# A change to a kernel

A Trainium2 kernel in raw Bass. Each change is traced through the code before it is run; then its result is given, and at the end why.

## The inputs

From the reference program:

~~~python
D_MODEL = 1024
BATCH = 1
SEQ = 1024
DEPTH = 1
MEM_LEN = 256
MIX_WIDTH = D_MODEL
FOX_HEADS = 8
FOX_HEAD_DIM = (MIX_WIDTH // 2) // FOX_HEADS
FOX_WIDTH = FOX_HEADS * FOX_HEAD_DIM
GDN_HEADS = 4
GDN_HEAD_DIM = (MIX_WIDTH // 2) // GDN_HEADS
GDN_WIDTH = GDN_HEADS * GDN_HEAD_DIM
CONV_WIDTH = 4
GDN_CHUNK = 64
Q_BLOCK = 128
XATTN_HEADS = 4
XATTN_HEAD_DIM = 128
XATTN_WIDTH = XATTN_HEADS * XATTN_HEAD_DIM
D_FF = 4 * D_MODEL
EPS = 1e-6
NEG_INF = -1e30
IN_SIZES = [3 * FOX_WIDTH, FOX_HEADS, 3 * GDN_WIDTH, GDN_HEADS, GDN_HEADS, GDN_WIDTH]
IN_DIM = sum(IN_SIZES)
IN_OFFSETS = [int(o) for o in np.cumsum(IN_SIZES)[:-1]]
kernel_name = "hymba_fox_gdn_memxattn_block"
_drawn_inputs = setup_inputs
def setup_inputs(seed: int = 0) -> dict:
    key = jax.random.key(seed)
    ks = jax.random.split(key, 26)
    L = DEPTH
    f32 = jnp.float32
    def nrm(k, shape, scale):
        return jax.random.normal(k, shape, f32) * scale
    def gain(k, dim):
        return 1.0 + 0.02 * jax.random.normal(k, (L, dim), f32)
    dt = jnp.exp(jax.random.uniform(ks[10], (L, GDN_HEADS), f32,
                                    minval=np.log(0.001), maxval=np.log(0.1)))
    return {
        "x": nrm(ks[0], (BATCH, SEQ, D_MODEL), 1.0),
        "mem": nrm(ks[1], (BATCH, MEM_LEN, D_MODEL), 1.0),
        "norm_mix_g": gain(ks[2], D_MODEL),
        "w_in": nrm(ks[3], (L, D_MODEL, IN_DIM), D_MODEL ** -0.5),
        "fox_qnorm_g": gain(ks[4], FOX_HEAD_DIM),
        "fox_knorm_g": gain(ks[5], FOX_HEAD_DIM),
        "fox_f_bias": 2.0 + 0.5 * jax.random.normal(ks[6], (L, FOX_HEADS), f32),
        "fox_onorm_g": gain(ks[7], FOX_HEAD_DIM),
        "gdn_conv_w": nrm(ks[8], (L, CONV_WIDTH, 3 * GDN_WIDTH), CONV_WIDTH ** -0.5),
        "gdn_A_log": jnp.log(jax.random.uniform(ks[9], (L, GDN_HEADS), f32, minval=1.0, maxval=16.0)),
        "gdn_dt_bias": dt + jnp.log(-jnp.expm1(-dt)),
        "gdn_onorm_g": gain(ks[11], GDN_HEAD_DIM),
        "w_out": nrm(ks[12], (L, MIX_WIDTH, D_MODEL), MIX_WIDTH ** -0.5),
        "norm_xattn_g": gain(ks[13], D_MODEL),
        "mem_norm_g": gain(ks[14], D_MODEL),
        "w_cq": nrm(ks[15], (L, D_MODEL, XATTN_WIDTH), D_MODEL ** -0.5),
        "w_ckv": nrm(ks[16], (L, D_MODEL, 2 * XATTN_WIDTH), D_MODEL ** -0.5),
        "xattn_qnorm_g": gain(ks[17], XATTN_HEAD_DIM),
        "xattn_knorm_g": gain(ks[18], XATTN_HEAD_DIM),
        "w_co": nrm(ks[19], (L, XATTN_WIDTH, D_MODEL), XATTN_WIDTH ** -0.5),
        "norm_mlp_g": gain(ks[20], D_MODEL),
        "w_mlp1": nrm(ks[21], (L, D_MODEL, D_FF), D_MODEL ** -0.5),
        "w_mlp2": nrm(ks[22], (L, D_FF, D_MODEL), D_FF ** -0.5),
    }
def setup_inputs(seed=0):
    import zlib
    import numpy as np
    out = dict(_drawn_inputs(seed))
    spreads = {}
    factors = {'fox_qnorm_g': 6.38,
     'fox_knorm_g': 5.479,
     'fox_onorm_g': 4.646,
     'gdn_onorm_g': 7.529,
     'norm_xattn_g': 8.0,
     'mem_norm_g': 8.0,
     'xattn_qnorm_g': 8.0,
     'xattn_knorm_g': 8.0,
     'norm_mlp_g': 10.775}
    for name, (base, spread) in spreads.items():
        noise = np.random.default_rng([zlib.crc32(name.encode()), seed]).standard_normal(out[name].shape)
        drawn = base * np.exp(spread * noise) if base else spread * noise
        out[name] = __import__('jax').numpy.asarray(drawn.astype(out[name].dtype))
    for name, factor in factors.items():
        out[name] = (out[name] * factor).astype(out[name].dtype)
    return out
~~~

## The kernel

This version passes the check below. Parts that the changes do not touch are left out, as marked.

~~~python
import math
from contextlib import ExitStack
import concourse.bass as bass
from concourse import mybir
F32 = mybir.dt.float32
F32R = mybir.dt.float32r
BF16 = mybir.dt.bfloat16
ALU = mybir.AluOpType
ACT = mybir.ActivationFunctionType
AX = mybir.AxisListType
P = 128
D = 1024
S = 1024
KT = D // P
NT = S // P
HALF = 512
FH, FD = 8, 64
GH, GD = 4, 128
XH, XD = 4, 128
MEM = 256
# ... lines 21 to 26 stand in the diff
STEPS = GH
CONV = 4
LEVELS = 7
GK, GQ, GV, FQ, FK, FV, GZ = range(7)
STEP_TILES = 7
OUT_TILES, CK_TILES, CV_TILES, CQ_TILES, CO_TILES = KT, XH, XH, XH, KT // 2
FF_GROUPS, FF_PER = 8, 4
W2_TILES = KT // 2
T_MIX = 0
T_OUT = T_MIX + STEPS * STEP_TILES
T_CK = T_OUT + OUT_TILES
T_CV = T_CK + CK_TILES
T_CQ = T_CV + CV_TILES
T_CO = T_CQ + CQ_TILES
T_MLP = T_CO + CO_TILES
TILES = T_MLP + FF_GROUPS * (FF_PER + W2_TILES)
PHASES = [(T_MIX, STEPS, STEP_TILES), (T_OUT, (T_MLP - T_OUT) // 4, 4),
          (T_MLP, FF_GROUPS, FF_PER + W2_TILES)]
# ... lines 45 to 55 left out
def mixer_schedule():
# ... lines 57 to 60 left out
    main += [("proj", FQ, q) for q in range(4)]
# ... lines 62 to 83 left out
    for i, piece in enumerate(rest):
        out.append(piece)
# ... lines 86 to 95 left out
def build_layer(nc, xt, memt, wstream, wgate, consts, vecs, out):
    with ExitStack() as ctx:
# ... lines 98 to 101 left out
        raw = sb("raw", [P, 2, KT * P])
# ... lines 103 to 163 left out
        part_hi = tsb("part_hi", [P, FF_PER, S], F32R)
        part_lo = tsb("part_lo", [P, FF_PER, S], F32R)
        rms = tsb("rms", [P, S])
        tmp = tsb("tmp", [P, 2, S])
        kx = tsb("kx", [P, XH, MEM])
        vx = tsb("vx", [P, XH, MT, P])
        vh = tsb("vh", [P, 2, MT, P])
        mx = tsb("mx", [P, KT * MEM])
        kv = tsb("kv", [P, 2, XH * MEM])
# ... lines 173 to 184 left out
        w_split = sem("w_split")
        w_used = sem("w_used")
# ... lines 187 to 198 left out
        silu_done = sem("silu_done")
# ... lines 200 to 203 left out
        scores_ready, max_ready, probs_ready, turned, o_done, rl_ready, o_read = (
            sem(s) for s in ("scores_ready", "max_ready", "probs_ready", "turned", "o_done", "rl_ready", "o_read"))
        probT_by = [sem("probT_act"), sem("probT_dve")]
        o_sq, o_ss, o_ln, o_r, o_scaled, o_normed, o_turned, o_staged = (
            sem(s) for s in ("o_sq", "o_ss", "o_ln", "o_r", "o_scaled", "o_normed", "o_turned", "o_staged"))
        stored_f, stored_g = sem("stored_f"), sem("stored_g")
        g_full = {6: sem("g_full6"), 7: sem("g_full7")}
        g_empty = {6: sem("g_empty6"), 7: sem("g_empty7")}
# ... lines 212 to 221 left out
        xq_squared, xq_sums, xq_ln, xq_rms, xq_ready, xs_ready, xmax_ready, xe_ready, xr_ready = (
            sem(s) for s in ("xq_squared", "xq_sums", "xq_ln", "xq_rms", "xq_ready", "xs_ready", "xmax_ready",
                             "xe_ready", "xr_ready"))
        xp_ready, xp_turned, xpT_act, xpT_dve, xo_done, xo_hi, xo_lo, co_even, w2_even = (
            sem(s) for s in ("xp_ready", "xp_turned", "xpT_act", "xpT_dve", "xo_done", "xo_hi", "xo_lo", "co_even",
                             "w2_even"))
        ff_relu, ff_sq, ff_hi, ff_lo = (sem(s) for s in ("ff_relu", "ff_sq", "ff_hi", "ff_lo"))
        ff_used = sem("ff_used")
        stored = sem("stored")
        use = {}
        count = {6: 0, 7: 0}
        for piece in SCHEDULE:
            banks = {"k_in": [6], "k_out": [7, 6], "q_in": [7], "q_out": [6, 7], "v_in": [6],
                     "decay": [7], "kk": [6], "kq": [7], "t_first": [6], "lt": [7], "tlt": [6],
                     "tt": [7], "w": [6], "u": [7], "read": [6, 7], "write": [6],
                     "gdn_norm": [6, 7]}.get(piece[0], [])
            for b in banks:
                use[piece, b] = count[b]
                count[b] += 1
        for h in range(2):
            for c in range(4):
# ... lines 243 to 251 stand in the diff
            return ps[:, b:b + 2, :].rearrange("p b n -> p (b n)")
        def flat(ap):
            return ap.rearrange("p a b -> p (a b)")
        def evens(t, l):
            return t.rearrange("p c (n two s) -> p (c n) two s", two=2, s=2 ** l)[:, :, 0, :]
        def blocks(t, l):
            return t.rearrange("p c (n s) -> p (c n) s", s=2 ** l)
        def stream_slot(phase, m):
            return (m + (phase > 0)) % 2
        def loads(phase, it, m):
            slot = stream_slot(phase, m)
            if phase == 0:
                return (4 - slot) * it + m // 2 + 1
            base = (4 - slot) * STEPS + (0 if phase == 1 else (T_MLP - T_OUT) // 2)
            return base + PHASES[phase][2] // 2 * it + m // 2 + 1
        def copy_turned(eng, copy, i, u, g):
            c = TURNS[u, g]
# ... lines 269 to 275 stand in the diff
                src_ready(act, k)
                if k >= 3:
                    act.wait_ge(n_sum, 7 * q + k - 2)
                nc.scalar.activation(scratch(k) if k else acc, src(k), ACT.Square).then_inc(n_sq, 1)
            act.wait_ge(n_ps, q + 1)
            for b in range(0, n, HALF):
# ... lines 282 to 315 left out
        norm_mix = (0, S, lambda k: x[:, k, :], lambda eng, k: eng.wait_ge(x_loaded[k], 16), V_MIX,
# ... lines 317 to 321 left out
        norm_mem = (1, MEM, lambda k: mem_x[:, k, :], lambda eng, k: eng.wait_ge(mem_loaded, 16), V_MEM,
                    lambda k: hm_hi[:, k, :], lambda k: hm_lo[:, k, :], kv[:, 0, 0:MEM],
                    lambda k: kv[:, 1, MEM * (k % 2):MEM * (k % 2 + 1)], 6)
        def x_after_out(eng, k):
            eng.wait_ge(tail_read, 4 + k + 1)
        def x_after_cross(eng, k):
            eng.wait_ge(tail_read, 12 + k + 1)
# ... lines 329 to 334 left out
        def tail_tensor(pe, split_product):
            mm = nc.tensor.matmul
            def product(slot, w0, kts, pair, hi, lo, n=S, before=None):
                for b in range(0, n, HALF):
                    for j, k in enumerate(kts):
                        if before and b == 0:
                            before(k)
                        cols = slice(b, min(b + HALF, n))
                        op = split_product(ps[:, 2 * pair + b // HALF, 0:min(HALF, n)], slot, (k,),
                                           lambda k: hi[:, k, cols], lambda k: lo[:, k, cols], n,
                                           j == 0, j == len(kts) - 1, w0=w0 + j)
# ... lines 346 to 352 stand in the diff
                    op.then_inc(w_used, 1)
# ... lines 354 to 360 stand in the diff
                        before=(lambda k: pe.wait_ge(n_lo, KT + k + 1)) if hd == 0 else None).then_inc(w_used, 1)
            pe.wait_ge(kv_squared, 1)
            for b in range(2):
# ... lines 364 to 370 stand in the diff
            for hd in range(XH):
                for mt in range(MT):
                    n = hd * MT + mt
                    op = nc.tensor.transpose(ps[:, n // 4, P * (n % 4):P * (n % 4 + 1)],
                                             kv[:, 1, MEM * hd + P * mt:MEM * hd + P * (mt + 1)], ident)
            op.then_inc(vx_turned, 1)
            norm_pe(pe, 2, S, rms[:, :], 6)
            pe.wait_ge(vx_ready, 1)
# ... lines 379 to 386 stand in the diff
                    pe.wait_ge(xq_squared, it * 2 + j + 1)
# ... lines 388 to 403 stand in the diff
                                    kx[:, bass.ds(it * 2 + j, 1), :].rearrange("p a n -> p (a n)"), start=True, stop=True)
                        op.then_inc(xs_ready, 1)
                        pe.wait_ge(xp_ready, n + 1)
                        for mt in range(MT):
                            if n is not None and mt == 0 and j == 0 and g == 0:
                                pe.wait_ge(xq_ln, it * 4 + 4)
                            for t in range(4):
                                op = nc.tensor.transpose(ps[:, 6 + mt, P * t:P * (t + 1)], xp[:, t, P * mt:P * (mt + 1)],
# ... lines 412 to 427 stand in the diff
            norm_pe_wait(pe)
            norm_pe(pe, 3, S, rms[:, :], 6)
# ... lines 430 to 449 stand in the diff
        def tail_scalar(act):
            act.wait_ge(stored_f, 16 * STEPS)
            act.wait_ge(stored_g, 16 * STEPS)
            act.dma_start(mem_x, memt).then_inc(mem_loaded, 16)
            for k in range(KT):
                if k >= 2:
                    act.wait_ge(mixed_lo, k - 1)
                act.dma_start(tmp[:, k % 2, :], mixed[k]).then_inc(mixed_in[k % 2], 16)
                if k:
                    act.wait_ge(mixed_in[(k - 1) % 2], 16 * ((k - 1) // 2 + 1))
                    nc.scalar.copy(h_hi[:, k - 1, :], tmp[:, (k - 1) % 2, :]).then_inc(mixed_hi, 1)
            act.wait_ge(mixed_in[1], 16 * KT // 2)
            nc.scalar.copy(h_hi[:, KT - 1, :], tmp[:, (KT - 1) % 2, :]).then_inc(mixed_hi, 1)
            for k in range(KT):
# ... lines 464 to 470 stand in the diff
            for b in range(2):
                nc.scalar.activation(kv[:, 0, HALF * b:HALF * (b + 1)], ps[:, 2 * b + 1, :], ACT.Ln, bias=eps_t[:, :],
                                     scale=1.0 / XD).then_inc(kv_ln, 1)
# ... lines 474 to 496 stand in the diff
                    act.wait_ge(xq_ln, it * 4 + 2 * j + 2)
                    nc.scalar.activation(rms[:, :], rms[:, :], ACT.Exp, scale=-0.5).then_inc(xq_rms, 1)
                for j in range(2):
                    for g in range(2):
                        n = it * 4 + 2 * j + g
                        act.wait_ge(xmax_ready, n + 1)
                        for t in range(4):
                            op = nc.scalar.activation(xp[:, t, :], ps[:, 4 + t // 2, MEM * (t % 2):MEM * (t % 2 + 1)],
                                                      ACT.Exp, bias=xmax[:, t:t + 1], accum_out=xsum[:, t:t + 1])
                        op.then_inc(xe_ready, 1)
# ... lines 507 to 521 stand in the diff
                    nc.scalar.activation(t, t, ACT.Square).then_inc(ff_sq, 1)
        def tail_vector(dve):
            tt_ = nc.vector.tensor_tensor
            dve.wait_ge(stored_f, 16 * STEPS)
            dve.wait_ge(stored_g, 16 * STEPS)
            nc.vector.memset(xr[:, :], 0.0).then_inc(tail_read, 4)
            for k in range(KT):
                dve.wait_ge(mixed_hi, k + 1)
                tt_(h_lo[:, k, :], tmp[:, k % 2, :], h_hi[:, k, :].bitcast(F32), ALU.subtract).then_inc(mixed_lo, 1)
            for k in range(KT):
                dve.wait_ge(x_loaded[k], 32)
# ... lines 533 to 539 stand in the diff
            dve.wait_ge(kv_ln, 3)
            for hd in range(XH):
                tt_(kx[:, hd, :], ps[:, 2 * hd, 0:MEM], kv[:, 0, MEM * hd:MEM * (hd + 1)], ALU.mult).then_inc(kx_ready, 1)
            dve.wait_ge(vx_turned, 1)
            nc.vector.tensor_copy(vx[:, :, :, :].rearrange("p h m n -> p (h m n)"), bank2(0)).then_inc(vx_ready, 1)
            norm_add(dve, *norm_xat)
# ... lines 546 to 549 left out
            with dve.Fori(0, XH // 2) as it:
                for j in range(2):
                    dve.wait_ge(xq_rms, it * 2 + j + 1)
                    nc.vector.scalar_tensor_tensor(tmp[:, j, :], bank2(2 * j), gain_x[:, :], rms[:, :], ALU.mult,
                                                   ALU.mult).then_inc(xq_ready, 1)
                for j in range(2):
                    for g in range(2):
# ... lines 557 to 565 left out
                        nc.vector.tensor_copy(xpT[:, 1, :], ps[:, 7, :]).then_inc(xpT_dve, 1)
                        dve.wait_ge(xo_hi, n + 1)
                        cols = slice(HALF * g, HALF * (g + 1))
                        at = bass.ds(it * 2 + j, 1)
                        tt_(part_lo[:, at, cols].rearrange("p a n -> p (a n)"), ps[:, 4, :],
                            part_hi[:, at, cols].rearrange("p a n -> p (a n)").bitcast(F32), ALU.subtract
                            ).then_inc(xo_lo, 1)
# ... lines 573 to 579 stand in the diff
                    tt_(m, m, bank2(2 * j), ALU.add).then_inc(tail_read, 1)
            norm_add(dve, *norm_mlp)
            norm_apply(dve, *norm_mlp)
            with dve.Fori(0, FF_GROUPS) as it:
# ... lines 584 to 596 stand in the diff
                    tt_(x[:, j, :], x[:, j, :], bank2(2 * (j % 4)), ALU.add).then_inc(tail_read, 1)
        block = ctx.enter_context(nc.Block())
        @block.sync
        def _(sp):
            sp.dma_start(cst[:, :], consts).then_inc(consts_loaded, 16)
            sp.dma_start(vec[:, :], vecs).then_inc(consts_loaded, 16)
            for k in range(KT):
                sp.dma_start(x[:, k, :], xt[k]).then_inc(x_loaded[k], 16)
            sp.dma_start(gate_w[:, :, :], wgate).then_inc(gatew_loaded, 16)
            for phase, (first, turns, per) in enumerate(PHASES):
                with sp.Fori(0, turns) as it:
# ... lines 608 to 614 stand in the diff
                sp.wait_ge(tail_read, 12 + KT + (FF_GROUPS - 1) * KT + k + 1)
                sp.dma_start(out[k], x[:, k, :]).then_inc(stored, 16)
# ... lines 617 to 622 stand in the diff
            pool.wait_ge(gatew_rounded, 1)
            nc.gpsimd.tensor_tensor(gate_lo[:, :, :], gate_w[:, :, :], gate_hi[:, :, :].bitcast(F32),
                                    ALU.subtract).then_inc(gatew_split, 1)
            for phase, (first, turns, per) in enumerate(PHASES):
                with pool.Fori(0, turns) as it:
# ... lines 628 to 634 stand in the diff
                                                ALU.mult, ALU.mult).then_inc(w_rounded, 1)
                        pool.wait_ge(w_rounded, t + 1)
                        nc.gpsimd.tensor_tensor(flat(w_lo[:, slot, :, :]), raw[:, slot, :],
                                                flat(w_hi[:, slot, :, :]).bitcast(F32),
                                                ALU.subtract).then_inc(w_split, 1)
        @block.tensor
        def _(pe):
# ... lines 642 to 664 left out
            pe.wait_ge(gate_dve, 5)
            mm(ps[:, 3, 0:NT * (FH + GH)], tri, flat(glog[:, :, :]), start=True, stop=True)
            mm(ps[:, 4, 0:NT * (FH + GH)], ones, flat(glog[:, :, :]), start=True, stop=True).then_inc(cum_ps, 1)
            pe.wait_ge(cum_read, 2)
            pe.wait_ge(prepared, 1)
            with pe.Fori(0, STEPS) as i:
# ... lines 671 to 679 stand in the diff
                        cols = slice(HALF * b, HALF * (b + 1))
                        op = split_product(ps[:, 2 * (m % 2) + b, :], m % 2, (2 * q, 2 * q + 1),
                                           lambda k: h_hi[:, k, cols], lambda k: h_lo[:, k, cols], HALF,
                                           q == 0, q == 3, w0=2 * q)
                    if q == 3:
                        op.then_inc(w_used, 1)
# ... lines 686 to 692 stand in the diff
                        pe.wait_ge(qkT_copied, i * 4 + 2)
                    for n in range(NT):
                        op = nc.tensor.transpose(ps[:, 4 + n // 4, P * (n % 4):P * (n % 4 + 1)],
                                                 f_in[:, P * n:P * (n + 1)], ident)
                    op.then_inc(fox_turned, 1)
                def fox_out(t):
# ... lines 699 to 709 left out
                                                     qk_tok[:, t, n, hh, :], ident)
                        op.then_inc(qkT_turned, 1)
                def scores(u):
                    hh, n = divmod(u, NT)
                    b0 = 2 * (u % 2)
                    if u == 0:
# ... lines 716 to 722 stand in the diff
                        mm(ps[:, b0 + b, 0:w], qkT[0:QA, 0, hh, P * n:P * (n + 1)],
                           qkT[0:QA, 1, hh, HALF * b:HALF * b + w], start=True, stop=True)
                    mm(ps[:, b0 + n // 4, w - P:w], ident_b[:, :], neg_b[:, 0, :], start=False, stop=True,
                       skip_group_check=True).then_inc(scores_ready, 1)
                def turn(u):
                    pe.wait_ge(probs_ready, i * 16 + u + 1)
# ... lines 729 to 738 left out
                def values(u):
# ... lines 740 to 746 left out
                    op.then_inc(o_done, 1)
# ... lines 748 to 757 left out
                def turn4(piece, b, src):
                    pe.wait_ge(g_empty[b], free(i, piece, b))
                    for c in range(4):
                        op = nc.tensor.transpose(ps[:, b, P * c:P * (c + 1)], src(c), ident)
                    op.then_inc(g_full[b], 1)
                def times4(piece, b, lhs, rhs, n):
                    pe.wait_ge(g_empty[b], free(i, piece, b))
                    for c in range(4):
                        op = mm(ps[:, b, n * c:n * (c + 1)], lhs(c), rhs(c), start=True, stop=True)
                    op.then_inc(g_full[b], 1)
# ... lines 768 to 774 stand in the diff
                    turn4(("k_out", h), 7, chunk(stage[:, 1, :]))
# ... lines 776 to 782 stand in the diff
                    turn4(("q_out", h), 6, chunk(stage[:, 1, :]))
# ... lines 784 to 790 stand in the diff
                    pe.wait_ge(g_empty[7], free(i, piece, 7))
                    pe.wait_ge(g_tri, i * 2 + h + 1)
                    mm(ps[:, 7, :], ones, decay, start=True, stop=True)
                    for c in range(4):
                        op = mm(ps[:, 7, P * c:P * (c + 1)], ident_b[:, :], neg_b[:, 1, :], start=False,
                                stop=True, skip_group_check=True)
                    op.then_inc(g_full[7], 1)
                def kk(h):
                    pe.wait_ge(g_empty[7], empty(i, ("k_out", h), 7))
                    pe.wait_ge(g_empty[6], empty(i, ("k_out", h), 6))
                    times4(("kk", h), 6, chunk(kT), chunk(kbT), P)
                def kq(h):
                    pe.wait_ge(g_empty[6], empty(i, ("q_out", h), 6))
# ... lines 804 to 807 left out
                def lt_(h, l):
                    before = ("t_first", h) if l == 1 else ("tlt", h, l - 1)
                    pe.wait_ge(g_empty[6], empty(i, before, 6))
# ... lines 811 to 813 left out
                def tlt(h, l):
                    if l > 1:
                        pe.wait_ge(g_empty[7], empty(i, ("tt", h, l - 1), 7))
                    pe.wait_ge(g_empty[7], empty(i, ("lt", h, l), 7))
                    times4(("tlt", h, l), 6, lambda c: tmT[:, c, :], lambda c: lt_t[:, c, :], P // 2)
                def tt(h, l):
                    pe.wait_ge(g_empty[6], empty(i, ("tlt", h, l), 6))
                    turn4(("tt", h, l), 7, lambda c: tm[:, c, :])
                def w_(h):
                    pe.wait_ge(g_empty[7], empty(i, ("tt", h, LEVELS - 1), 7))
                    pe.wait_ge(g_tok, i * 8 + 4 * h + 2)
                    times4(("w", h), 6, chunk(kbe), lambda c: tmT[:, c, :], P)
                def u_(h):
                    pe.wait_ge(g_empty[6], empty(i, ("v_in", h), 6))
                    times4(("u", h), 7, lambda c: tmT[:, c, :], chunk(vb), P)
                def read(h, c):
                    piece = ("read", h, c)
                    if c == 0:
                        pe.wait_ge(g_empty[6], empty(i, ("w", h), 6))
                        pe.wait_ge(g_empty[7], empty(i, ("q_out", h), 7))
                    pe.wait_ge(g_empty[6], free(i, piece, 6))
                    mm(ps[:, 6, 0:P], stage[:, 0, P * c:P * (c + 1)], state[:, :], start=True, stop=True
                       ).then_inc(g_full[6], 1)
                    pe.wait_ge(g_empty[7], free(i, piece, 7))
                    mm(ps[:, 7, 0:P], state[:, :], qeT[:, P * c:P * (c + 1)], start=True, stop=False)
                def write(h, c):
                    pe.wait_ge(g_empty[6], empty(i, ("read", h, c), 6))
# ... lines 841 to 859 left out
        def _(act):
# ... lines 861 to 873 left out
                                 ).then_inc(gate_act, 1)
            act.wait_ge(gate_dve, 6)
            for kind, src in ((K_EG, cum), (K_EGL, tot), (K_EKD, glog)):
                nc.scalar.activation(gsc[:, kind, :, :], src[:, :, FH:].rearrange("p n g -> p g n"), ACT.Exp
                                     ).then_inc(gate_act, 1)
            with act.Fori(0, STEPS) as i:
# ... lines 880 to 903 stand in the diff
                    act.wait_ge(done_ss, n)
                    nc.scalar.activation(f_ln[:, :], f_ss[:, :], ACT.Ln, bias=eps_t[:, :], scale=scale).then_inc(done_ln, 1)
                    act.wait_ge(done_ln, n)
                    nc.scalar.activation(f_r[:, :], f_ln[:, :], ACT.Exp, scale=-0.5).then_inc(done_r, 1)
                def fox_in(t):
                    act.wait_ge(fox_turned, i * 3 + t + 1)
# ... lines 910 to 927 left out
                    nc.scalar.activation(probs[:, u % 2, 0:width], bank2(2 * (u % 2))[:, 0:width], ACT.Exp,
                                         bias=nmax[:, u % 2:u % 2 + 1]).then_inc(probs_ready, 1)
                    for g in range(u % NT // 4 + 1):
                        c = TURNS[u, g]
                        if c % 2 == 0:
                            copy_turned(act, nc.scalar.copy, i, u, g)
# ... lines 934 to 947 stand in the diff
                    nc.scalar.activation(g_ln[:, :], g_ss[:, :], ACT.Ln, bias=eps_t[:, :]).then_inc(g_lnd, 1)
                    act.wait_ge(g_lnd, n)
                def k_in(h):
                    act.wait_ge(g_full[6], full(i, ("k_in", h), 6))
                    nc.scalar.activation(stage[:, 0, :], ps[:, 6, :], ACT.Square).then_inc(g_sqd, 1)
                    rsqrt4(i * 4 + 2 * h + 1)
                    nc.scalar.activation(g_r[:, :], g_ln[:, :], ACT.Exp, scale=-0.5).then_inc(g_rd, 1)
                def q_in(h):
                    act.wait_ge(g_full[7], full(i, ("q_in", h), 7))
# ... lines 957 to 960 left out
                def copy_out(piece, b, dst):
                    act.wait_ge(g_full[b], full(i, piece, b))
# ... lines 963 to 969 left out
                def decay_(h):
                    act.wait_ge(g_full[7], full(i, ("decay", h), 7))
# ... lines 972 to 981 left out
                def write(h, c):
                    act.wait_ge(g_full[7], full(i, ("write", h, c), 7))
                    nc.scalar.copy(gq[:, HALF * h + P * c:HALF * h + P * (c + 1)], ps[:, 7, 0:P]).then_inc(g_empty[7], 1)
                def gdn_norm():
                    act.wait_ge(g_empty[7], free(i, ("gdn_norm",), 7))
                    nc.scalar.activation(gv, gq, ACT.Square).then_inc(gn_sq, 1)
                    for b in range(2):
                        act.wait_ge(g_full[6 + b], full(i, ("gdn_norm",), 6 + b))
# ... lines 990 to 999 stand in the diff
                        "tt": tt, "w": w_, "write": write, "gdn_norm": gdn_norm}
                for name, *args in SCHEDULE:
                    if name in step:
                        step[name](*args)
            tail_scalar(act)
        @block.vector
        def _(dve):
# ... lines 1007 to 1058 left out
            with dve.Fori(0, STEPS) as i:
# ... lines 1060 to 1066 left out
                def silu_rest(c, dst):
# ... lines 1068 to 1072 left out
                    tt_(dst, dst, den, ALU.mult).then_inc(silu_done, 1)
                def proj(m, q):
                    if q < 3 or m in (FQ, FK, FV):
                        return
                    dve.wait_ge(proj_read, i * STEP_TILES + m + 1)
# ... lines 1078 to 1110 left out
                    nc.vector.tensor_reduce(nmax[:, u % 2:u % 2 + 1], bank2(2 * (u % 2))[:, 0:width], AX.X, ALU.max,
                                            negate=True).then_inc(max_ready, 1)
                def turn(u):
                    for g in range(u % NT // 4 + 1):
                        if TURNS[u, g] % 2:
                            copy_turned(dve, nc.vector.tensor_copy, i, u, g)
# ... lines 1117 to 1123 stand in the diff
                def fox_norm():
                    o16 = tok16(o_tok[:, :, :, :])
                    dve.wait_ge(o_sq, i + 1)
                    nc.vector.tensor_reduce(f_ss[:, :], f_in[:, :].rearrange("p (n d) -> p n d", d=FD), AX.X, ALU.add
                                            ).then_inc(o_ss, 1)
                    dve.wait_ge(o_r, i + 1)
# ... lines 1130 to 1137 left out
                def k_in(h):
# ... lines 1139 to 1144 left out
                    dve.wait_ge(g_empty[6], empty(i, ("k_in", h), 6))
# ... lines 1146 to 1151 left out
                def q_in(h):
# ... lines 1153 to 1157 left out
                    dve.wait_ge(g_empty[7], empty(i, ("q_in", h), 7))
                    tt_(four(stage[:, 0, :]), four(stage[:, 1, :]), per_chunk(K_EG, h), ALU.mult).then_inc(g_tok, 1)
                def v_in(h):
                    dve.wait_ge(g_full[6], full(i, ("v_in", h), 6))
                    tt_(four(vb), four(ps[:, 6, :]), per_chunk(K_BETA, h), ALU.mult).then_inc(g_empty[6], 1)
                def kk(h):
                    dve.wait_ge(g_full[6], full(i, ("kk", h), 6))
                    dve.wait_ge(g_empty[7], empty(i, ("decay", h), 7))
                    tt_(flat(lt[:, :, :]), ps[:, 6, :], decay, ALU.mult).then_inc(g_empty[6], 1)
                    dve.wait_ge(g_empty[6], empty(i, ("kk", h), 6))
# ... lines 1168 to 1171 left out
                def kq(h):
                    dve.wait_ge(g_full[7], full(i, ("kq", h), 7))
                    tt_(decay, ps[:, 7, :], decay, ALU.mult).then_inc(g_empty[7], 1)
                def lt_(h, l):
                    dve.wait_ge(g_full[7], full(i, ("lt", h, l), 7))
# ... lines 1177 to 1179 left out
                def tlt(h, l):
                    dve.wait_ge(g_full[6], full(i, ("tlt", h, l), 6))
# ... lines 1182 to 1184 left out
                def u_(h):
                    dve.wait_ge(g_full[7], full(i, ("u", h), 7))
                    nc.vector.tensor_copy(flat(tm[:, :, :]), ps[:, 7, :]).then_inc(g_empty[7], 1)
                def read(h, c):
                    dve.wait_ge(g_full[6], full(i, ("read", h, c), 6))
                    if c == 0:
                        dve.wait_ge(g_empty[7], empty(i, ("u", h), 7))
                    tt_(vnew[:, :], tm[:, c, :], ps[:, 6, 0:P], ALU.subtract).then_inc(g_empty[6], 1)
                def write(h, c):
                    dve.wait_ge(g_full[6], full(i, ("write", h, c), 6))
# ... lines 1195 to 1228 left out
def kernel(**inputs):
# ... lines 1230 to 1247 left out
    for g in range(FF_GROUPS):
        stream += list(w1[FF_PER * g:FF_PER * (g + 1)]) + pairs(w2[FF_PER * P * g:FF_PER * P * (g + 1)])
# ... lines 1250 to 1271 left out
~~~

## The check

Each version is built for the chip and then run in the instruction-level simulator with its race detector on. The run must end, and the outputs must be finite and agree with the reference within bounds. A version can fail by a data race, a semaphore race, a deadlock, NaN or inf, wrong values, a read of memory that it has not written, or a refusal by the build. The simulator fills memory that was never written with NaN and refuses most reads of bytes that still belong to an earlier tile.

## Change 1, to the kernel above

~~~diff
--- before.py
+++ after.py
@@ -21,6 +21,7 @@
 MT = MEM // P
 DFF = 4 * D
 EPS = 1e-6
+ONE = 1
 NEG = -1e30
 GATES = FH + 2 * GH
 QA = FD + 2
@@ -243,9 +244,10 @@
                 use[("write", h, c), 7] = use[("read", h, c), 7]
         def full(i, piece, b):
             return i * count[b] + use[piece, b] + 1
-        empty = full
+        def empty(i, piece, b):
+            return ONE + i * count[b] + use[piece, b] + 1
         def free(i, piece, b):
-            return i * count[b] + use[piece, b]
+            return ONE + i * count[b] + use[piece, b]
         def bc(ap, n):
             return ap.unsqueeze(2).to_broadcast([P, ap.shape[1], n])
         def bank2(b):
@@ -269,7 +271,7 @@
             width = P * (min(4 * g + 4, u % NT + 1) - 4 * g)
             eng.wait_ge(turned, i * N_TURNS + c + 1)
             before = next((v for (v, w), d in TURNS.items() if d == c - 4), -1)
-            eng.wait_ge(o_done, i * 16 + before + 1)
+            eng.wait_ge(o_done, ONE + i * 16 + before + 1)
             copy(probsT[:, c % 4, 0:width], ps[:, 4 + c % 2, 0:width]).then_inc(probT_by[c % 2], 1)
         def norm_act(act, q, n, src, src_ready, gain, hi, lo, acc, scratch, bank):
             for k in range(KT):
@@ -346,7 +348,7 @@
                 return op
             with pe.Fori(0, OUT_TILES // 4) as it:
                 for j in range(4):
-                    pe.wait_ge(w_split, it * 4 + T_OUT + j + 1)
+                    pe.wait_ge(w_split, ONE + it * 4 + T_OUT + j + 1)
                     pe.wait_ge(tail_read, it * 4 + j + 1)
                     op = product(stream_slot(1, j), 0, range(KT), j, h_hi, h_lo,
                                  before=(lambda k: pe.wait_ge(mixed_lo, k + 1)) if j == 0 else None)
@@ -354,7 +356,7 @@
             pe.wait_ge(tail_read, 4 + OUT_TILES)
             norm_pe(pe, 1, MEM, kv[:, 0, 0:MEM], 6)
             for hd in range(XH):
-                pe.wait_ge(w_split, T_CK + hd + 1)
+                pe.wait_ge(w_split, ONE + T_CK + hd + 1)
                 if hd == 0:
                     pe.wait_ge(n_ln, 3)
                 product(stream_slot(1, hd), 0, range(KT), hd, hm_hi, hm_lo, MEM,
@@ -364,7 +366,7 @@
                 mm(ps[:, 2 * b + 1, :], ones, kv[:, 0, HALF * b:HALF * (b + 1)], start=True, stop=True
                    ).then_inc(kv_sums, 1)
             for hd in range(XH):
-                pe.wait_ge(w_split, T_CV + hd + 1)
+                pe.wait_ge(w_split, ONE + T_CV + hd + 1)
                 pe.wait_ge(kx_ready, hd + 1)
                 product(stream_slot(1, hd), 0, range(KT), hd, hm_hi, hm_lo, MEM).then_inc(w_used, 1)
             pe.wait_ge(vt_copied, XH)
@@ -379,8 +381,8 @@
             pe.wait_ge(n_ln, 5)
             with pe.Fori(0, XH // 2) as it:
                 for j in range(2):
-                    pe.wait_ge(w_split, it * 2 + T_CQ + j + 1)
-                    pe.wait_ge(xq_ready, it * 2)
+                    pe.wait_ge(w_split, ONE + it * 2 + T_CQ + j + 1)
+                    pe.wait_ge(xq_ready, ONE + it * 2)
                     product(stream_slot(1, j), 0, range(KT), j, h_hi, h_lo,
                             before=(lambda k: pe.wait_ge(n_lo, 2 * KT + k + 1)) if j == 0 else None).then_inc(w_used, 1)
                 for j in range(2):
@@ -388,16 +390,16 @@
                     if j:
                         pe.wait_ge(xq_ln, it * 4 + 2)
                     else:
-                        pe.wait_ge(xpT_act, it * 4)
-                        pe.wait_ge(xpT_dve, it * 4)
+                        pe.wait_ge(xpT_act, ONE + it * 4)
+                        pe.wait_ge(xpT_dve, ONE + it * 4)
                     for b in range(2):
                         mm(ps[:, 6 + b, :], ones, tmp[:, j, HALF * b:HALF * (b + 1)], start=True, stop=True
                            ).then_inc(xq_sums, 1)
                 for j in range(2):
-                    pe.wait_ge(xq_ready, it * 2 + j + 1)
+                    pe.wait_ge(xq_ready, ONE + it * 2 + j + 1)
                     for g in range(2):
                         n = it * 4 + 2 * j + g
-                        pe.wait_ge(xo_lo, n)
+                        pe.wait_ge(xo_lo, ONE + n)
                         for t in range(4):
                             q0 = HALF * g + P * t
                             op = mm(ps[:, 4 + t // 2, MEM * (t % 2):MEM * (t % 2 + 1)], tmp[:, j, q0:q0 + P],
@@ -412,16 +414,16 @@
                                                          ident)
                             op.then_inc(xp_turned, 1)
                         pe.wait_ge(vh_ready, it * 2 + j + 1)
-                        pe.wait_ge(xpT_act, n + 1)
-                        pe.wait_ge(xpT_dve, n + 1)
+                        pe.wait_ge(xpT_act, ONE + n + 1)
+                        pe.wait_ge(xpT_dve, ONE + n + 1)
                         for mt in range(MT):
                             op = mm(ps[:, 4, :], vh[:, j, mt, :], xpT[:, mt, :], start=(mt == 0), stop=(mt == MT - 1))
                         op.then_inc(xo_done, 1)
-            pe.wait_ge(xo_lo, 2 * XH)
+            pe.wait_ge(xo_lo, ONE + 2 * XH)
             with pe.Fori(0, CO_TILES // 2) as it:
                 for j in range(4):
                     if j % 2 == 0:
-                        pe.wait_ge(w_split, it * 2 + T_CO + j // 2 + 1)
+                        pe.wait_ge(w_split, ONE + it * 2 + T_CO + j // 2 + 1)
                     pe.wait_ge(tail_read, it * 4 + 9 + j)
                     op = product(stream_slot(1, j // 2), 4 * (j % 2), range(XH), j, part_hi, part_lo)
                     op.then_inc(w_used if j % 2 else co_even, 1)
@@ -430,20 +432,20 @@
             pe.wait_ge(n_ln, 7)
             with pe.Fori(0, FF_GROUPS) as it:
                 for j in range(FF_PER):
-                    pe.wait_ge(w_split, it * 8 + T_MLP + j + 1)
+                    pe.wait_ge(w_split, ONE + it * 8 + T_MLP + j + 1)
                     pe.wait_ge(tail_read, it * 8 + 17 + j)
                     product(stream_slot(2, j), 0, range(KT), j, h_hi, h_lo,
                             before=(lambda k: pe.wait_ge(n_lo, 3 * KT + k + 1)) if j == 0 else None).then_inc(w_used, 1)
                 for j in range(KT):
                     m = FF_PER + j // 2
                     if j % 2 == 0:
-                        pe.wait_ge(w_split, it * 8 + T_MLP + m + 1)
+                        pe.wait_ge(w_split, ONE + it * 8 + T_MLP + m + 1)
                     if j < 4:
                         pe.wait_ge(ff_relu, it * 4 + j + 1)
                     else:
                         pe.wait_ge(tail_read, it * 8 + 17 + j)
                     op = product(stream_slot(2, m), 4 * (j % 2), range(FF_PER), j % 4, part_hi, part_lo,
-                                 before=(lambda k: pe.wait_ge(ff_lo, it * 4 + k + 1)) if j == 0 else None)
+                                 before=(lambda k: pe.wait_ge(ff_lo, ONE + it * 4 + k + 1)) if j == 0 else None)
                     op.then_inc(w_used if j % 2 else w2_even, 1)
         def norm_pe_wait(pe):
             pe.wait_ge(tail_read, 12 + KT)
@@ -464,7 +466,7 @@
                 act.dma_start(x[:, k, :], xt[k]).then_inc(x_loaded[k], 16)
             norm_act(act, *norm_mem)
             for hd in range(XH):
-                act.wait_ge(w_used, T_CK + hd + 1)
+                act.wait_ge(w_used, ONE + T_CK + hd + 1)
                 op = nc.scalar.activation(kv[:, 0, MEM * hd:MEM * (hd + 1)], ps[:, 2 * hd, 0:MEM], ACT.Square)
             op.then_inc(kv_squared, 1)
             act.wait_ge(kv_sums, 2)
@@ -474,23 +476,23 @@
             act.wait_ge(kv_ln, 2)
             nc.scalar.activation(kv[:, 0, :], kv[:, 0, :], ACT.Exp, scale=-0.5).then_inc(kv_ln, 1)
             for hd in range(XH):
-                act.wait_ge(w_used, T_CV + hd + 1)
+                act.wait_ge(w_used, ONE + T_CV + hd + 1)
                 nc.scalar.copy(kv[:, 1, MEM * hd:MEM * (hd + 1)], ps[:, 2 * hd, 0:MEM]).then_inc(vt_copied, 1)
             norm_act(act, *norm_xat)
             act.wait_ge(n_lo, 3 * KT)
             with act.Fori(0, XH // 2) as it:
                 for j in range(2):
                     act.wait_ge(vx_ready, 1)
-                    act.wait_ge(xo_done, it * 4)
+                    act.wait_ge(xo_done, ONE + it * 4)
                     nc.scalar.copy(vh[:, j, :, :], vx[:, bass.ds(it * 2 + j, 1), :, :].rearrange("p a m n -> p (a m) n")
                                    ).then_inc(vh_ready, 1)
                 for j in range(2):
-                    act.wait_ge(w_used, it * 2 + T_CQ + j + 1)
+                    act.wait_ge(w_used, ONE + it * 2 + T_CQ + j + 1)
                     nc.scalar.activation(tmp[:, j, :], bank2(2 * j), ACT.Square).then_inc(xq_squared, 1)
                 for j in range(2):
                     act.wait_ge(xq_sums, it * 4 + 2 * j + 2)
                     if j:
-                        act.wait_ge(xq_ready, it * 2 + 1)
+                        act.wait_ge(xq_ready, ONE + it * 2 + 1)
                     for b in range(2):
                         nc.scalar.activation(rms[:, HALF * b:HALF * (b + 1)], ps[:, 6 + b, :], ACT.Ln, bias=eps_t[:, :],
                                              scale=1.0 / XD).then_inc(xq_ln, 1)
@@ -507,15 +509,15 @@
                         act.wait_ge(xp_turned, n * 2 + 1)
                         nc.scalar.copy(xpT[:, 0, :], ps[:, 6, :]).then_inc(xpT_act, 1)
                         act.wait_ge(vx_ready, 1)
-                        act.wait_ge(xo_done, n + 1)
+                        act.wait_ge(xo_done, ONE + n + 1)
                         nc.scalar.copy(part_hi[:, bass.ds(it * 2 + j, 1), HALF * g:HALF * (g + 1)
                                                ].rearrange("p a n -> p (a n)"), ps[:, 4, :]).then_inc(xo_hi, 1)
             norm_act(act, *norm_mlp)
             act.wait_ge(n_lo, 4 * KT)
             with act.Fori(0, FF_GROUPS) as it:
                 for j in range(FF_PER):
-                    act.wait_ge(w_used, it * 8 + T_MLP + j + 1)
-                    act.wait_ge(ff_lo, it * 4 + max(j - 1, 0))
+                    act.wait_ge(w_used, ONE + it * 8 + T_MLP + j + 1)
+                    act.wait_ge(ff_lo, ONE + it * 4 + max(j - 1, 0))
                     t = tmp[:, j % 2, :]
                     nc.scalar.activation(t, bank2(2 * j), ACT.Relu).then_inc(ff_relu, 1)
                     act.wait_ge(ff_relu, it * 4 + j + 1)
@@ -533,7 +535,7 @@
             norm_add(dve, *norm_mem)
             with dve.Fori(0, OUT_TILES // 4) as it:
                 for j in range(4):
-                    dve.wait_ge(w_used, it * 4 + T_OUT + j + 1)
+                    dve.wait_ge(w_used, ONE + it * 4 + T_OUT + j + 1)
                     m = x[:, bass.ds(it * 4 + j, 1), :].rearrange("p a n -> p (a n)")
                     tt_(m, m, bank2(2 * j), ALU.add).then_inc(tail_read, 1)
             norm_apply(dve, *norm_mem)
@@ -573,7 +575,7 @@
             with dve.Fori(0, CO_TILES // 2) as it:
                 for j in range(4):
                     if j % 2:
-                        dve.wait_ge(w_used, it * 2 + T_CO + j // 2 + 1)
+                        dve.wait_ge(w_used, ONE + it * 2 + T_CO + j // 2 + 1)
                     else:
                         dve.wait_ge(co_even, it * 2 + j // 2 + 1)
                     m = x[:, bass.ds(it * 4 + j, 1), :].rearrange("p a n -> p (a n)")
@@ -584,13 +586,13 @@
                 for j in range(FF_PER):
                     dve.wait_ge(ff_sq, it * 4 + j + 1)
                     if j == 0:
-                        dve.wait_ge(w_used, it * 8 + T_MLP)
+                        dve.wait_ge(w_used, ONE + it * 8 + T_MLP)
                     nc.vector.tensor_copy(part_hi[:, j, :], tmp[:, j % 2, :]).then_inc(ff_hi, 1)
                     dve.wait_ge(ff_hi, it * 4 + j + 1)
                     tt_(part_lo[:, j, :], tmp[:, j % 2, :], part_hi[:, j, :].bitcast(F32), ALU.subtract).then_inc(ff_lo, 1)
                 for j in range(KT):
                     if j % 2:
-                        dve.wait_ge(w_used, it * 8 + T_MLP + FF_PER + j // 2 + 1)
+                        dve.wait_ge(w_used, ONE + it * 8 + T_MLP + FF_PER + j // 2 + 1)
                     else:
                         dve.wait_ge(w2_even, it * 4 + j // 2 + 1)
                     dve.wait_ge(tail_read, it * 8 + 20)
@@ -608,7 +610,7 @@
                     for m in range(per):
                         t = it * per + first + m
                         slot = stream_slot(phase, m)
-                        sp.wait_ge(w_split, t if phase == 0 and m == 0 else t - 1)
+                        sp.wait_ge(w_split, ONE + t if phase == 0 and m == 0 else t - 1)
                         sp.dma_start(raw[:, slot, :], wstream[bass.ds(t, 1)].rearrange("a p n -> (a p) n")
                                      ).then_inc(raw_loaded[slot], 16)
             for k in range(KT):
@@ -617,6 +619,9 @@
             sp.wait_ge(stored, 16 * KT)
         @block.gpsimd
         def _(pool):
+            for s in (w_split, w_used, o_read, silu_done, o_staged, o_done, g_empty[6], g_empty[7], xq_ready, xo_lo,
+                      xo_done, ff_lo, xpT_act, xpT_dve):
+                pool.sem_inc(s, ONE)
             pool.wait_ge(gatew_loaded, 16)
             nc.gpsimd.tensor_scalar(gate_hi[:, :, :], gate_w[:, :, :], 1.0, 1.0, ALU.mult, ALU.mult
                                     ).then_inc(gatew_rounded, 1)
@@ -628,7 +633,7 @@
                     for m in range(per):
                         t = it * per + first + m
                         slot = stream_slot(phase, m)
-                        pool.wait_ge(w_used, t if phase == 0 and m == 0 else t - 1)
+                        pool.wait_ge(w_used, ONE + t if phase == 0 and m == 0 else t - 1)
                         pool.wait_ge(raw_loaded[slot], 16 * loads(phase, it, m))
                         pool.nop(nofuse=True)
                         nc.gpsimd.tensor_scalar(flat(w_hi[:, slot, :, :]), raw[:, slot, :], 1.0, 1.0,
@@ -671,9 +676,9 @@
                 def proj(m, q):
                     t = i * STEP_TILES + m
                     if q == 0:
-                        pe.wait_ge(w_split, t + 1)
+                        pe.wait_ge(w_split, ONE + t + 1)
                         if m < 2:
-                            pe.wait_ge(o_read, i * 16)
+                            pe.wait_ge(o_read, ONE + i * 16)
                         else:
                             pe.wait_ge(proj_read, i * STEP_TILES + m - 1)
                     for b in range(2):
@@ -686,7 +691,7 @@
                 def fox_in(t):
                     pe.wait_ge(proj_read, i * STEP_TILES + FQ + t + 1)
                     if t == 0:
-                        pe.wait_ge(o_staged, i)
+                        pe.wait_ge(o_staged, ONE + i)
                     elif t == 1:
                         pe.wait_ge(qk_scaled, i * 2 + 1)
                     else:
@@ -716,7 +721,7 @@
                         pe.wait_ge(qkT_copied, i * 4 + 4)
                         pe.wait_ge(proj_read, i * STEP_TILES + 7)
                     if u >= 2:
-                        pe.wait_ge(o_read, i * 16 + u - 1)
+                        pe.wait_ge(o_read, ONE + i * 16 + u - 1)
                     width = P * (n + 1)
                     for b in range(n // 4 + 1):
                         w = min(HALF, width - HALF * b)
@@ -768,7 +773,7 @@
                 def chunk(ap):
                     return lambda c: ap[:, P * c:P * (c + 1)]
                 def k_in(h):
-                    pe.wait_ge(silu_done, i * 4 + 1)
+                    pe.wait_ge(silu_done, ONE + i * 4 + 1)
                     turn4(("k_in", h), 6, chunk(gk[:, HALF * h:HALF * (h + 1)]))
                 def k_out(h):
                     pe.wait_ge(g_empty[6], empty(i, ("k_in", h), 6))
@@ -776,7 +781,7 @@
                     pe.wait_ge(g_tok, i * 8 + 4 * h + 1)
                     turn4(("k_out", h), 6, chunk(stage[:, 0, :]))
                 def q_in(h):
-                    pe.wait_ge(silu_done, i * 4 + 2)
+                    pe.wait_ge(silu_done, ONE + i * 4 + 2)
                     turn4(("q_in", h), 7, chunk(gq[:, HALF * h:HALF * (h + 1)]))
                 def q_out(h):
                     pe.wait_ge(g_empty[7], empty(i, ("q_in", h), 7))
@@ -784,7 +789,7 @@
                     pe.wait_ge(g_tok, i * 8 + 4 * h + 4)
                     turn4(("q_out", h), 7, chunk(stage[:, 0, :]))
                 def v_in(h):
-                    pe.wait_ge(silu_done, i * 4 + 3)
+                    pe.wait_ge(silu_done, ONE + i * 4 + 3)
                     turn4(("v_in", h), 6, chunk(gv[:, HALF * h:HALF * (h + 1)]))
                 def decay_(h):
                     piece = ("decay", h)
@@ -880,24 +885,21 @@
                 def proj(m, q):
                     if q < 3:
                         return
-                    act.wait_ge(w_used, i * STEP_TILES + m + 1)
+                    act.wait_ge(w_used, ONE + i * STEP_TILES + m + 1)
                     src = bank2(2 * (m % 2))
                     if m in (GK, GQ, GV):
                         c = (GK, GQ, GV).index(m)
-                        act.wait_ge(silu_done, i * 4 + c)
+                        act.wait_ge(silu_done, ONE + i * 4 + c)
                         nc.scalar.copy(g_in[:, CONV - 1:], src).then_inc(proj_read, 1)
                         act.wait_ge(conv_acc, i * 12 + 4 * c + 4)
                         dst = (gk, gq, gv)[c]
                         nc.scalar.activation(g_in[:, CONV - 1:], dst, ACT.Exp, scale=-1.0).then_inc(silu_exp, 1)
                     elif m == GZ:
-                        act.wait_ge(silu_done, i * 4 + 3)
-                        act.wait_ge(stored_g, i * 16)
+                        act.wait_ge(silu_done, ONE + i * 4 + 3)
                         nc.scalar.copy(gz, src).then_inc(silu_exp, 1)
                         nc.scalar.activation(g_in[:, CONV - 1:], src, ACT.Exp, scale=-1.0).then_inc(proj_read, 1)
                     else:
-                        if m == FQ:
-                            act.wait_ge(stored_f, i * 16)
-                        else:
+                        if m != FQ:
                             act.wait_ge(fox_turned, i * 3 + m - FQ)
                         nc.scalar.copy(f_in[:, :], src).then_inc(proj_read, 1)
                 def rsqrt16(scale, done_ss, done_ln, done_r, n):
@@ -934,14 +936,14 @@
                 def values(u):
                     pass
                 def fox_norm():
-                    act.wait_ge(o_read, i * 16 + 16)
+                    act.wait_ge(o_read, ONE + i * 16 + 16)
                     nc.scalar.activation(f_in[:, :], o_tok[:, :, :, :].rearrange("p n h d -> p (n h d)"), ACT.Square
                                          ).then_inc(o_sq, 1)
                     rsqrt16(1.0 / FD, o_ss, o_ln, o_r, i + 1)
                 def fox_store():
                     act.wait_ge(o_turned, i + 1)
                     nc.scalar.copy(f_in[:, :], bank2(4)).then_inc(o_staged, 1)
-                    act.wait_ge(o_staged, i + 1)
+                    act.wait_ge(o_staged, ONE + i + 1)
                     act.dma_start(mixed[bass.ds(i, 1)].rearrange("a p n -> (a p) n"), f_in[:, :]).then_inc(stored_f, 16)
                 def rsqrt4(n):
                     act.wait_ge(g_ssd, n)
@@ -990,10 +992,12 @@
                         nc.scalar.activation(gk[:, HALF * b:HALF * (b + 1)], ps[:, 6 + b, :], ACT.Ln, bias=eps_t[:, :],
                                              scale=1.0 / GD).then_inc(g_empty[6 + b], 1)
                     for b in range(2):
-                        act.wait_ge(g_empty[6 + b], i * count[6 + b] + count[6 + b])
+                        act.wait_ge(g_empty[6 + b], ONE + i * count[6 + b] + count[6 + b])
                     nc.scalar.activation(gk, gk, ACT.Exp, scale=-0.5).then_inc(gn_rms, 1)
                     act.wait_ge(g_out, i + 1)
                     act.dma_start(mixed[bass.ds(i + STEPS, 1)].rearrange("a p n -> (a p) n"), gz).then_inc(stored_g, 16)
+                    act.wait_ge(stored_f, i * 16 + 16)
+                    act.wait_ge(stored_g, i * 16 + 16)
                 step = {"proj": proj, "fox_in": fox_in, "fox_out": fox_out, "scores": scores, "turn": turn,
                         "values": values, "fox_norm": fox_norm, "fox_store": fox_store, "k_in": k_in,
                         "k_out": k_out, "q_in": q_in, "q_out": q_out, "decay": decay_, "t_first": t_first,
@@ -1117,7 +1121,7 @@
                 def values(u):
                     hh, n = divmod(u, NT)
                     src = ps[:, 2 * (u % 2), :]
-                    dve.wait_ge(o_done, i * 16 + u + 1)
+                    dve.wait_ge(o_done, ONE + i * 16 + u + 1)
                     nc.vector.reciprocal(rl[:, u % 2:u % 2 + 1], src[:, FD:FD + 1]).then_inc(rl_ready, 1)
                     dve.wait_ge(rl_ready, i * 16 + u + 1)
                     ts_(o_tok[:, n, hh, :], src[:, 0:FD], rl[:, u % 2:u % 2 + 1], None, ALU.mult).then_inc(o_read, 1)
~~~

### Trace

1. The diff, in order.
- `ONE = 1` is added.
- `empty` becomes its own function; `empty` and `free` gain `ONE`, and `full` does not. Semaphores `g_empty[6]` and `g_empty[7]`, PSUM banks 6 and 7.
- `copy_turned`: the `o_done` wait gains `ONE`.
- `tail_tensor`: waits on `w_split`, `xq_ready`, `xpT_act`, `xpT_dve`, `xo_lo` and `ff_lo` gain `ONE`.
- `tail_scalar`: waits on `w_used`, `xo_done`, `xq_ready` and `ff_lo` gain it.
- `tail_vector`: waits on `w_used` gain it.
- Sync stream loop: `ONE + t if phase == 0 and m == 0 else t - 1` on `w_split`, guarding `raw`.
- GpSimd: a new loop of `pool.sem_inc(s, ONE)` over fourteen semaphores.
- GpSimd stream loop: the same conditional form on `w_used`, guarding `w_hi` and `w_lo`.
- Mixer tensor code: `w_split`, `o_read`, `o_staged` and `silu_done` gain `ONE`.
- Mixer scalar code: `w_used`, `silu_done`, `o_read`, `o_staged` and the `g_empty` waits in `gdn_norm` gain it. The early `stored_f` and `stored_g` waits go, and two waits at the end of `gdn_norm` replace them.
- Vector `values`: `o_done` gains it.

2. Bias of `g_empty`. Can an old wait lose its meaning? The semaphore begins at 1 after `pool.sem_inc`. `free(0, piece, 6)` with use 0 is now 1, and `empty(0, piece, 6)` is 2. After the first real increment the value is 2. In `gdn_norm` the wait is `ONE + i * count[6 + b] + count[6 + b]`, matching the same shift. `full` concerns `g_full`, which is not in the pool's list, so its targets stay right.

3. Does the bias increment leave a wait open to different increments? Value 2 on `w_used` needs the pool's 1 and PE's first 1. PE reaches its first `w_used` increment only after `pe.wait_ge(w_split, ONE + t + 1)`, so after a pool `tensor_tensor` that stands after all the bias increments in the pool's stream. The `silu_done`, `o_read`, `o_done`, `g_empty` and tail increments hang on projections behind that same wait. The bias is therefore in place before those real increments. `w_split` is incremented by the pool alone. This question closes on the placement of the new loop at the head of the pool's block.

4. Moved store waits. Before, `f_in` and `gz` were overwritten in trip i only after `16 * i` on `stored_f` and `stored_g`. Now trip i ends with `act.wait_ge(stored_f, i * 16 + 16)` and the same for `stored_g`. Both DMAs of trip 0 are issued by the same scalar queue: `fox_store` carries the first, and `gdn_norm` issues the second just before the waits. Whether `fox_store` precedes `gdn_norm` in `SCHEDULE` depends on lines left out; were it later, the wait for 16 on `stored_f` would never be met. Nothing printed indicates that, but it is not shown either. Trip 1 would find both at 16 and may write the buffers again.

5. The sync stream wait. How does Python read `ONE + t if phase == 0 and m == 0 else t - 1`? Addition binds tighter than the conditional, so it is `(ONE + t)` for phase 0 with m 0, and plain `t - 1` otherwise. The second arm has no `ONE`, yet `w_split` has been raised by 1. What does each arm need? `raw` is `[P, 2, KT * P]`, and tile t shares its slot with tile t-2 inside a phase-0 trip. Reusing the slot requires t-1 real splits, so a biased value of t. The code asks for t-1, which is one split short.

6. First trips by hand, phase 0, it = 0.
- m = 0, t = 0, slot 0: wait for 1, met by the pool's bias. The DMA of tile 0 writes `raw[:, 0, :]`.
- m = 1, t = 1, slot 1: wait for 0, met. The DMA writes `raw[:, 1, :]`.
- m = 2, t = 2, slot 0: wait for 1. The bias alone meets it, with no split done. The DMA of tile 2 writes `raw[:, 0, :]`.

Does anything else hold tile 2 back? Between these DMAs the sync queue has only this wait. The pool's reader of tile 0 is `tensor_scalar(flat(w_hi[:, slot, :, :]), raw[:, slot, :], ...)`, followed by `tensor_tensor(..., raw[:, slot, :], ...)` with `.then_inc(w_split, 1)`. Neither is awaited by the DMA of tile 2. The DMA of tile 0 is not awaited either: the Trainium skill's page on DMA states that two DMAs through one queue are not ordered in their writes, and only the full completion count shows that data has landed. So both a write against a write and a write against a read on slot 0 are unordered.

7. Middle and last trips. In trip 1, m = 3, t = 10, the wait is 9, or 8 real splits: tiles 0 to 7. Tile 8 holds slot 1 and may still be read. In the last MLP trip, it = 7, m = 7, t is `T_MLP + 63`; the wait is t-1, or t-2 real splits, so tile t-2 may be unfinished. For m = 0 in phase 0, t = 7, the wait is 8, or seven splits, which covers tile 6 in slot 0. Only the `else` arm is short.

8. The pool's weight wait has the same form on `w_used`. At t = 2 it asks for 1, met by the bias, with PE's product on tile 0 perhaps unfinished or unstarted. The pool then writes `w_hi[:, 0]` and `w_lo[:, 0]`, which PE reads through `split_product(..., m % 2, ...)`. The pool's only other waits there are on `raw_loaded[slot]` and its own `w_rounded`, which say nothing of PE. This is a second race, over weights.

9. A side effect on `raw_loaded[0]`. With tiles 0 and 2 in flight together, both add 16 to it, and the pool's wait for `16 * loads(0, 0, 0)` = 16 can be filled by a mixture of the two. The skill warns of exactly this for two DMAs sharing one semaphore. It is a semaphore race too, but a consequence of the same early issue. The overlapping writes to `raw` arise when tile 2's DMA is issued, and they do not depend on how that semaphore is judged.

10. Remaining waits, briefly. `xo_lo` with `ONE + n` at n = 0 gives 1, the bias; `ONE + 2 * XH` gives 9 for eight real increments. `ff_lo` with `ONE + it * 4 + max(j - 1, 0)` shifts evenly. `w_used` with `ONE + it * 8 + T_MLP` matches `w_used` after T_MLP tiles. No early tail wait is left without its bias apart from the two stream loops.

11. Weighing. The one-short `else` arms let the sync queue refill a `raw` slot that the pool still needs, from tile 2 on, and let the pool refill weights under PE. Nothing stands between the first of these and its victim on any schedule. The semaphore ambiguity on `raw_loaded` is the nearest rival as the reported fault, and wrong values would come later. The forecast is a data race on `raw`.

Verdict before the run: it fails with a data race (chance of passing: 3 in 100).

### Result

The version failed with a data race.

~~~text
RaceCondition: Single-core race (core 0)
WRITE(raw) without proper synchronization with prior op WRITE(raw) that updates raw_loaded0 to 16, but this WRITE only waited on raw_loaded0 >= 0. Both are SDMA packets (numbered per (queue, engine) ring, over the whole run, in the order their producers registered them): prior is packets on HWDGE queue of SP (qSPDynamicHW) engines 0,1,2,3,4,5,6,7,8,9,10,11,12,13,14,15 (#11 on engine 0); current is packets on HWDGE queue of SP (qSPDynamicHW) engines 0,1,2,3,4,5,6,7,8,9,10,11,12,13,14,15 (#13 on engine 0): same ring (engine 0), but no packet from #11 up to (not including) #13 carries DMB or WB,  [cut]
Prior Instruction I-77 :  SP DMACopy out=[dt.float32@raw_set:[[2048, 128], [1, 1024]], R64[SP_bcreg0_lo:SP_bcreg0_hi]] in=[dt.float32@wstream_set:R[SP_tmp_75][[1024, 128], [1, 1024]], R64[SP_bcreg0_lo:SP_bcreg0_hi]] queue=qSPDynamicHW mode=Copy oob_is_err=True cce_op=AluOpType.bypass single_packet=False ant_dge_precooked=True  update:S[raw_loaded0]+=16
Current Instruction I-91 :  SP DMACopy out=[dt.float32@raw_set:[[2048, 128], [1, 1024]], R64[SP_bcreg0_lo:SP_bcreg0_hi]] in=[dt.float32@wstream_set:R[SP_tmp_89][[1024, 128], [1, 1024]], R64[SP_bcreg0_lo:SP_bcreg0_hi]] queue=qSPDynamicHW mode=Copy oob_is_err=True cce_op=AluOpType.bypass single_packet=False ant_dge_precooked=True  update:S[raw_loaded0]+=16
~~~

## Trying a fix

Steps 5 and 6 found it: the unbiased `t - 1` arm. Packets #11 and #13 fit tiles 0 and 2 after eleven earlier SP loads; both write `raw` and update `raw_loaded0`. Step 8 gives the same slip on `w_used`. The message is cut. Both arms need `ONE`.

~~~diff
--- before.py
+++ after.py
@@ -611,5 +611,5 @@
                         t = it * per + first + m
                         slot = stream_slot(phase, m)
-                        sp.wait_ge(w_split, ONE + t if phase == 0 and m == 0 else t - 1)
+                        sp.wait_ge(w_split, ONE + (t if phase == 0 and m == 0 else t - 1))
                         sp.dma_start(raw[:, slot, :], wstream[bass.ds(t, 1)].rearrange("a p n -> (a p) n")
                                      ).then_inc(raw_loaded[slot], 16)
@@ -634,5 +634,5 @@
                         t = it * per + first + m
                         slot = stream_slot(phase, m)
-                        pool.wait_ge(w_used, ONE + t if phase == 0 and m == 0 else t - 1)
+                        pool.wait_ge(w_used, ONE + (t if phase == 0 and m == 0 else t - 1))
                         pool.wait_ge(raw_loaded[slot], 16 * loads(phase, it, m))
                         pool.nop(nofuse=True)
~~~

Tile 2 now waits for `w_split` at 2, the bias plus the split of tile 0, which follows the landing of that tile. The weight slot likewise waits for PE. No circular wait arises, since these are the original counts shifted by one. What may still be hidden is a fault in the moved `stored_f` wait, if `fox_store` came after `gdn_norm`, or a left-out wait without its bias. Both look unlikely from the printed order of work. Chance of passing: 88 in 100.

The patched version passed the check.

The pass confirms that tile 2's DMA now waits for a real split of tile 0, so the patch cures the fault; the patched version was not run on a chip. It gives up none of the change and adds no order beyond the original counts. The two hunks ran together, so the `w_used` hunk is not proven alone. The forecast's "Both look unlikely from the printed order of work" was a guess at left-out lines.

## Why change 1 failed

The deciding rule is in the message and in the Trainium skill's DMA page: the writes of two DMAs through one ring are not ordered. Before the change, 1 on `w_split` meant a finished split of tile 0. That split followed the pool's wait on `raw_loaded[slot]`, so tile 0's landing was ordered too. A chip would be exposed as well, and the early DMA may also overwrite `raw` while GpSimd still reads it (not run).

The trace in hindsight. The forecast was right. Steps 5 and 6 decided it, and both hold. Step 4 left open whether `fox_store` precedes `gdn_norm`, since `SCHEDULE` is partly left out; the patched version keeps those end-of-trip waits and passes, so they are met in the simulator. Step 3 placed several semaphores behind the first projection partly from lines not printed, and the same pass supports it. The second race, on `w_hi` and `w_lo` in step 8, and the mixed count on `raw_loaded[0]` in step 9 were not reported; the patched version removes the ground for both.

To carry over. When a semaphore is given a starting bias, evaluate each shifted wait that contains a conditional expression arm by arm, and check the first reuse of a slot against the bias alone.
